# A change to a kernel

A Trainium2 kernel in raw Bass. Each change is traced through the code before it is run; then its result is given, and at the end why.

## The inputs

From the reference program:

~~~python
D_MODEL = 1024
BATCH = 1
SEQ = 256
DEPTH = 2
N_MIXERS = 2
N_Q_HEADS = 8
N_KV_HEADS = 2
HEAD_DIM = D_MODEL // N_Q_HEADS
Q_PER_KV = N_Q_HEADS // N_KV_HEADS
ROT_DIM = HEAD_DIM // 4
ROPE_THETA = 500000.0
WINDOW = 128
BLOCK = 128
D_RNN = 3 * D_MODEL // 2
N_RNN_BLOCKS = 16
RNN_BLOCK_W = D_RNN // N_RNN_BLOCKS
CONV_W = 4
CONV_LEFT = 2
LRU_C = 8.0
D_FF = 4 * D_MODEL
DN_ALPHA = (2.0 * DEPTH) ** 0.25
DN_BETA = (8.0 * DEPTH) ** -0.25
LN_EPS = 1e-5
ADA_INIT = 0.5
N_ATTN_LAYERS = (DEPTH + N_MIXERS - 1) // N_MIXERS
N_RNN_LAYERS = DEPTH // N_MIXERS
DEPTH_2 = 1
GRID_W = 64
CTX_LEN = 256
D_HY = D_MODEL // 4
D_HG = D_MODEL // 2
D_FN = D_MODEL // 4
D_MIX = D_HY + D_HG + D_FN
HY_ORDER = 2
HY_SHORT_CONV = 3
HY_BANDS = 16
HY_EMB_DIM = 1 + 2 * HY_BANDS
HY_FILTER_HIDDEN = 64
HY_DECAY_TARGET = 1e-2
HY_FAST_DECAY_PCT = 0.3
HY_SLOW_DECAY_PCT = 1.5
D_HY_PROJ = (HY_ORDER + 1) * D_HY
HG_HEAD_DIM = 128
HG_HEADS = D_HG // HG_HEAD_DIM
HG_CHUNK = 64
FN_GROUPS = 4
def setup_inputs(seed=0):
    out = dict(first_inputs(seed))
    for name, value in second_inputs(seed + 1).items():
        if name != "x":
            out[name + "_2"] = value
    return out
def setup_inputs(seed=0):
    import zlib
    import numpy as np
    out = dict(_drawn_inputs(seed))
    spreads = {}
    factors = {'attn_sinks': 8.0,
     'rnn_conv_b': 3.234,
     'rnn_b_a': 31.35,
     'rnn_b_x': 27.615,
     'ctx_2': 25.58,
     'c_ctx_2': 8.0,
     'hy_conv_b_2': 4.297,
     'hy_filt_b1_2': 2.976,
     'hy_filt_b2_2': 2.761,
     'hy_bias_2': 2.977,
     'hg_norm_g_2': 2.816,
     'fn_b_2': 8.0,
     'fn_norm_g_2': 2.697,
     'hy_filt_freq_2': 2.799,
     'hy_norm_g_2': 4.267}
    for name, (base, spread) in spreads.items():
        noise = np.random.default_rng([zlib.crc32(name.encode()), seed]).standard_normal(out[name].shape)
        drawn = base * np.exp(spread * noise) if base else spread * noise
        out[name] = __import__('jax').numpy.asarray(drawn.astype(out[name].dtype))
    for name, factor in factors.items():
        out[name] = (out[name] * factor).astype(out[name].dtype)
    return out
~~~

## The kernel

This version passes the check below. Parts that the changes do not touch are left out, as marked.

~~~python
import collections
import math
import numpy as np
import concourse.bass as bass
from concourse import mybir
F32 = mybir.dt.float32
F32R = mybir.dt.float32r
U32 = mybir.dt.uint32
I32 = mybir.dt.int32
ALU = mybir.AluOpType
ACT = mybir.ActivationFunctionType
AX = mybir.AxisListType.X
D, S, P = 1024, 256, 128
# ... lines 14 to 16 left out
NE = 16
# ... lines 18 to 22 left out
RING = 6
# ... lines 24 to 28 left out
def _cols(spec):
    at, out = 0, {}
    for name, n in spec:
        out[name] = (at, at + n)
        at += n
    return out, at
# ... lines 35 to 41 left out
T2COL, T2N = _cols([("dc", 512), ("ds", 512), ("ic", 512), ("is", 512), ("flc", 512), ("fls", 512),
                    ("fcc", 128), ("fcs", 128), ("lmask", 1024), ("iota", 16), ("zf", 256), ("decf", 512), ("decb", 512)])
W_QKV, W_ATT, W_MLP0, W_RNN, W_MLP1, W_IN2, W_OUT2, W_MOE, W_END = 0, 12, 20, 84, 132, 196, 224, 232, 424
# ... lines 45 to 48 left out
RNN_AT = {key: W_RNN + n for n, key in enumerate(RNN_SEQ)}
A2_TURNS = ((0,), (1, 12), (2,), (3, 13), (4, 14), (5, 15), (6, 7), ())
A2_ORDER = [8, 9, 10, 11] + [c for turn in A2_TURNS for c in turn] + list(range(16, 24))
ADA_COL = [2 * j for j in range(48)] + [96 + 2 * j for j in A2_ORDER]
POOL_PIECES = (1, 6, 11)
MOD_FIRST, MOD_LN0, MOD_LN1, MOD_LN2, MOD_CTX, MOD_POS, MOD_MOE = range(7)
MOE_SEQ = [(0, "g", n) for n in range(4)] + [(0, "u", n) for n in range(4)]
# ... lines 56 to 61 stand in the diff
    mlp = "ww" + "wawaww" * 8
    pieces = lambda chunks: "".join(2 * c for c in chunks)
    order = pieces("a" * 8 + "w" * 6 + "a" * 8 + "wa" * 4 + mlp)
    for b in range(NB):
        order += "aa" + "ww" * (b < 14) + "w" * (b >= 3)
    mlp = "ww" + "".join("w" + "a" * (len(turn) > 0) + "w" + "a" * (len(turn) > 1) + "ww" for turn in A2_TURNS)
# ... lines 68 to 70 left out
    for piece in range(2 * N_CHUNKS):
        kind = "p" if piece in POOL_PIECES else order[piece]
        out.append((kind, n[kind]))
        n[kind] += 1
    assert n["w"] == W_END
    return out
STREAM = stream_order()
# ... lines 78 to 96 stand in the diff
    act dve pool
    lam_abs lam_exp silu_c silu_c2 silu_cc ones
    t2 x_high x_low x_add x_next
    qk_out rope_mm rope_ps qk v_out score_mm sc smax exp prob pt_mm pt pv_mm ot
    mean_mm xc sq var_mm root
    relu relu2 h_high h_low
    xp gt xcv gate_mm gate_ps gates ti_read tl scan gelu y_gated
    f_sig sin_mm sin_arg sin filt_mm hs kf_mm kf v_val kc kct_mm kct st_mm st
    q_sig q_out zp g_sig g_out fz conv_done
# ... lines 106 to 112 stand in the diff
        self.nc = nc
        self.total = 53208
        self.base = (nc.sbuf_base + 31) // 32 * 32
        self.at = 0
        view, rounded, place = self.view, self.rounded, self.place
        PS = self.PS = nc.alloc_psum_tensor("ps", [P, 8, 512], F32)
        kt = lambda ap, n=KT: ap.rearrange("p (k t) -> p k t", k=n)
        self.kt = kt
        self.ring = view("ring", place(RING * HALF), RING * HALF)
        self.WH = rounded("w_high", place(SLOTS * HALF), SLOTS * HALF)
        self.WL = rounded("w_low", place(SLOTS * HALF), SLOTS * HALF)
        self.X = kt(view("x", place(2048), 2048))
        aT1, aT2, aC = place(2048), place(2048), place(2048)
        self.T1, self.T2 = kt(view("t_one", aT1, 2048)), kt(view("t_two", aT2, 2048))
        self.CB = view("cond", aC, 2048).rearrange("p (a n) -> p a n", a=2)
        self.MOD = view("mod", place(160), 160)
        self.PAR = view("par", place(PN), PN)
        self.RPAR = view("rpar", place(RN), RN, BW)
        self.ident = view("ident", place(P), P)
        self.ONES = view("ones", place(P), P)
        aM = place(384)
        self.MISC = view("misc", aM, 384)
        self.RS = view("rs", place(512), 512)
        aKF = place(2048)
        self.KF = view("kf", aKF, 2048)
        place(P)
        aX, aXL = place(4096), place(4096)
        self.XH = rounded("x_high", aX, 4096).rearrange("p (s k t) -> p s k t", s=2, k=KT)
        self.XL = rounded("x_low", aXL, 4096).rearrange("p (s k t) -> p s k t", s=2, k=KT)
        aB = self.at
# ... lines 143 to 151 left out
        self.ada_halves = [view("ada_half", aT1 + 1024 * j, 1024) for j in range(2)]
# ... lines 153 to 160 left out
        self.H1 = tuple(rounded("h1_" + n, aB + m * 1024, 1024).rearrange("p (a n) -> p a n", a=2) for m, n in enumerate(("high", "low")))
# ... lines 162 to 171 left out
        self.GT, self.Y = pbt("gt", aB, 4096, NB), pbt("y", aT1, 4096, NB)
# ... lines 173 to 188 left out
        self.HS = view("hs", aT1, 1024).rearrange("p (o b c) -> p o b c", o=2, b=2)
        self.HD = view("hd", aT1 + 1024, 1024).rearrange("p (o b c) -> p o b c", o=2, b=2)
# ... lines 191 to 208 left out
        self.QKP = ((self.QP, self.KP), (view("qp", aT1 + 512, 1024), view("kp", aTab2 + T2COL["decf"][0], 1024)))
# ... lines 210 to 214 left out
        self.ONEHOT = view("onehot", aB + 7168, 2 * CAP).rearrange("p (b s) -> p b s", b=2)
        self.SCAT = view("scat", aB + 8448, 1280).rearrange("p (i t) -> p i t", i=5)
        self.ROUT = view("rout", aB + 9728, 1024)
        self.MTAB = view("moe_tab", aB + 10752, MN)
        self.SGe, self.HE = (view(n, aX + 5120 + m * 1024, 1024).rearrange("p (a n) -> p a n", a=2) for m, n in enumerate(("sge", "he")))
# ... lines 220 to 225 stand in the diff
        return a
    def view(self, name, a, n, p=P):
        assert a + n <= self.total
        lo = a // 8 * 8
        return self.nc.alloc_sbuf_tensor_at(f"{name}_{lo}_{n}", [p, a + n - lo], F32, offset=self.base + 4 * lo)[:, a - lo:]
# ... lines 231 to 244 left out
    def piece(self, c):
# ... lines 246 to 252 left out
class Order:
    def __init__(self, engine, own):
        self.engine, self.own, self.sem, self.counts = engine, own, None, {}
    def __call__(self, op, *a, inc=None, **k):
        if self.sem is not None:
            self.engine.wait_ge(self.sem, self.counts[self.sem])
        self.sem = inc or self.own
        self.counts[self.sem] = self.counts.get(self.sem, 0) + 1
        return op(*a, **k).then_inc(self.sem, 1)
def load_program(nc, m, s, arrived, stream, moe, outT):
    sp = nc.sync
    groups = {}
    for c in range(2 * N_CHUNKS):
        if c >= RING:
            kind, n = STREAM[c - RING]
            if kind == "w" and WHOLE[n]:
                sp.wait_ge(s.used, n + 1)
            elif kind == "w":
                sp.wait_ge(s.w_low, split_upto(n + 1))
            elif kind == "a":
                sp.wait_ge(s.ada, n + 1)
            else:
                sp.wait_ge(s.ada_pool, n + 1)
        if c < N_STATIC:
            sp.dma_start(m.piece(c), stream[c]).then_inc(arrived[c % RING], 16)
            continue
# ... lines 279 to 289 stand in the diff
        sp.dma_start(outT[:, 4 * half:4 * half + 4, :], m.X[:, 4 * half:4 * half + 4, :]).then_inc(s.out, 16)
    sp.wait_ge(s.out, 32)
def tensor_program(nc, m, s, arrived):
    pe, PS = nc.tensor, m.PS
    def mm(out, stationary, moving, start, stop):
        return pe.matmul(out, stationary, moving, start=start, stop=stop, skip_group_check=True)
    def mm3(out, left, right, start, stop):
        mm(out, left[0], right[0], start, False)
        mm(out, left[0], right[1], False, False)
        return mm(out, left[1], right[0], False, stop)
    def weight(w, lo, n=P, p=P):
        return m.high(w, lo, n, p), m.low(w, lo, n, p)
    def pair(hl, *ix):
        return hl[0][ix], hl[1][ix]
    def out_tile(w, out, src, x_low=None, order=range(KT)):
        pe.wait_ge(s.w_low, split_upto(w + 1))
        for k in order:
            if x_low is not None and k % 2 == 0:
                pe.wait_ge(s.x_low, x_low + k // 2)
            ins = mm3(out, weight(w, k * P), pair(src, slice(None), k), k == order[0], k == order[-1])
        ins.then_inc(s.used, 1)
    def whole(w):
        c = W_AT[w]
        pe.wait_ge(arrived[c % RING], 16 * (c // RING + 1))
        return m.piece(c)
    def second_product(w, src_half, first, p=P):
        pe.wait_ge(s.w_low, split_upto(w + 1))
        for k in range(KT):
            ins = mm3(PS[:, 4 + k // 2, (k % 2) * 256:(k % 2 + 1) * 256], weight(w, k * P, P, p), src_half, first and k % 2 == 0, False)
        ins.then_inc(s.used, 1)
    XIN = (m.XH[:, 0], m.XL[:, 0])
    pe.wait_ge(s.ones, 1)
    for n2 in range(5):
        bank = n2 % 2
        if n2 >= 2:
            pe.wait_ge(s.qk_out, n2 - 1)
        for j in range(2):
            out_tile(W_QKV + 2 * n2 + j, PS[:, bank, j * 256:(j + 1) * 256], XIN, x_splits(MOD_FIRST) + 1 if n2 == 0 and j == 0 else None)
# ... lines 328 to 332 left out
        mm(PS[0:32, 2 + bank, :], m.tab("roper", 32), m.QK[0:32, 2 * n2:2 * n2 + 2, :], True, True).then_inc(s.rope_mm, 1)
    pe.wait_ge(s.qk_out, 5)
    for half in range(2):
        w = W_QKV + 10 + half
        pe.wait_ge(s.w_low, split_upto(w + 1))
        for b in range(2):
            for k in range(4):
                kk = 4 * half + k
                ins = mm3(PS[:, b, 0:256], pair(XIN, slice(None), kk, slice(b * P, (b + 1) * P)), weight(w, k * 256, 256), kk == 0, kk == KT - 1)
        ins.then_inc(s.used, 1)
# ... lines 343 to 373 left out
    def project(w0, src, order=range(KT), there=None):
        for n2 in range(4):
            for j in range(2):
                w = w0 + 2 * n2 + j
                out = PS[:, 4 + n2, j * 256:(j + 1) * 256]
                if there is None or w > w0:
                    out_tile(w, out, src, None, order)
                    continue
                pe.wait_ge(s.w_low, split_upto(w + 1))
                for k in order:
                    pe.wait_ge(s.mix_low, there[k])
                    ins = mm3(out, weight(w, k * P), pair(src, slice(None), k), k == order[0], k == order[-1])
                ins.then_inc(s.used, 1)
    pe.wait_ge(s.ot, 4)
    for n in range(KT):
        piece = whole(W_ATT + n)
        for k in range(KT):
            ins = mm(PS[:, 4 + n // 2, (n % 2) * 256:(n % 2 + 1) * 256], piece[:, k * P:(k + 1) * P], m.OT[:, k, :], k == 0, k == KT - 1)
        ins.then_inc(s.used, 1)
    def layer_norm(r):
        for k in range(KT):
            pe.wait_ge(s.x_add, 8 * r + k + 1)
# ... lines 396 to 408 left out
    def mlp(w0, t0, turns, x_low):
        for i in range(turns):
# ... lines 411 to 416 left out
            for a in range(2):
                pe.wait_ge(s.h_low, 2 * t + a + 1)
                for j in range(2):
                    second_product(w0 + 8 * i + 4 + 2 * a + j, pair(m.H1, slice(None), a, slice(j * 256, (j + 1) * 256)), t % 8 == 0 and a == 0 and j == 0)
# ... lines 421 to 423 left out
    def z_of(b):
        bank = b % 2
        if b >= 2:
            pe.wait_ge(s.gt, b - 1)
        for j in range(2):
            piece = whole(RNN_AT["z", b, j])
# ... lines 430 to 433 left out
            ins.then_inc(s.used, 1)
# ... lines 435 to 445 left out
    def out_of(b):
        piece = whole(RNN_AT["o", b, 0])
# ... lines 448 to 450 left out
        ins.then_inc(s.used, 1)
# ... lines 452 to 490 left out
    for t in range(8):
        bank = t % 4
# ... lines 493 to 500 left out
        ins.then_inc(s.used, 1)
# ... lines 502 to 504 left out
    for half in range(4):
# ... lines 506 to 512 left out
        ins.then_inc(s.used, 1)
# ... lines 514 to 529 left out
        ins = pe.transpose(PS[:, 4 + n // 4, (n % 4) * P:(n % 4 + 1) * P], m.KC[:, n // 2, (n % 2) * P:(n % 2 + 1) * P], m.ident)
# ... lines 531 to 544 left out
    def levels():
# ... lines 546 to 577 left out
        for half in range(2):
            ins = mm(PS[:, 6 + half, :], m.ONES, m.QP[:, half * 512:(half + 1) * 512], True, True)
        ins.then_inc(s.sum_mm, 1)
        yield
    def hyena_and_fourier():
        for o in range(2):
# ... lines 584 to 596 left out
            for r, tb in enumerate(("dc", "ds")):
# ... lines 598 to 604 left out
            for n in range(2):
                for r, tb in enumerate(("ic", "is")):
# ... lines 607 to 615 left out
        for b in range(2):
            for n in range(2):
                for r, tb in enumerate(("fcc", "fcs")):
# ... lines 619 to 623 left out
        for n in range(2):
            for r, tb in enumerate(("flc", "fls")):
# ... lines 626 to 648 left out
    for b in range(2):
        for k in range(KT):
            ins = mm(PS[:, 4 + b, 0:NE], m.T2[:, k, b * P:(b + 1) * P], m.par("rw", k * NE, NE), k == 0, k == KT - 1)
# ... lines 652 to 673 left out
        ins = mm(PS[:, 2, b * P:(b + 1) * P], m.ONES, m.DIAG[:, b, :], True, True)
# ... lines 675 to 680 left out
    def other_tokens():
        for k in range(KT):
            pe.wait_ge(s.xg_low, 4 if k < 4 else k + 1)
            for b in range(2):
                ins = mm(PS[:, 4 + k % 4, 0:CAP - 256], m.XT[:, b, k * P:(k + 1) * P], m.ONEHOT[:, b, 256:CAP], b == 0, b == 1)
            ins.then_inc(s.xg_mm, 1)
    def hidden(p, kind, n):
        w = MOE_AT[p, kind, n]
        pe.wait_ge(s.w_low, split_upto(w + 1))
        for a, tile in enumerate(tiles_of(p)):
            for k in (2 * n, 2 * n + 1):
                if p == 0 and kind == "g" and a == 0 and k % 2 == 0:
                    pe.wait_ge(s.xg_low, n + 1)
                slots = slice(tile * P, (tile + 1) * P)
                ins = mm3(PS[:, (0 if kind == "g" else 2) + a, :], (m.XGH[:, k, slots], m.XGL[:, k, slots]), weight(w, (k % 2) * 512, 512), k == 0, k == KT - 1)
        ins.then_inc(s.used, 1)
# ... lines 697 to 706 stand in the diff
            pe.wait_ge(s.cw, 1)
        for n in range(4):
            hidden(p, "u", n)
    def turn(p):
        for a in range(len(tiles_of(p))):
            pe.wait_ge(s.h, tiles_upto(p - 1) + a + 1)
            for k in range(4):
# ... lines 714 to 749 stand in the diff
    for r in range(4):
        scatter(3, r)
    square_sums(SQ_END, m.MEAN, m.T2, KT)
def scalar_program(nc, m, s, arrived, cvec, par, rpar, xT, tab, ident_d, gw, ctxT, posT, tab2, fpar, moe_tab):
    act, PS = nc.scalar, m.PS
    op = Order(act, s.act)
    split = [0]
    def A(out, in_, func, inc=None, **k):
        op(act.activation, out, in_, func, inc=inc, **k)
    def high_upto(w):
        while split[0] < split_upto(min(w, W_END)):
            n = SPLIT[split[0]]
            c = W_AT[n]
            act.wait_ge(arrived[c % RING], 16 * (c // RING + 1))
            if split[0] >= SLOTS:
                act.wait_ge(s.used, SPLIT[split[0] - SLOTS] + 1)
            A(m.high(n), m.piece(c), ACT.Copy, s.w_high)
            split[0] += 1
# ... lines 768 to 774 left out
    A(m.CB[:, 0, :], m.CB[:, 0, :], ACT.Silu, s.silu_c)
# ... lines 776 to 778 left out
    for n, piece in enumerate(POOL_PIECES):
        half = m.ada_halves[n % 2]
        act.wait_ge(s.ada_pool, n + 1)
        A(half, half, ACT.Copy, s.ada_half, accum_out=m.MOD[:, piece:piece + 1])
    act.wait_ge(s.in_par, 16)
    def modulated(n, s_=0):
        for p in range(4):
            act.wait_ge(s.t2, 4 * n + p + 1)
            A(m.XH[:, s_, 2 * p:2 * p + 2, :], m.T2[:, 2 * p:2 * p + 2, :], ACT.Copy, s.x_high)
# ... lines 788 to 794 left out
        A(dst, src, ACT.Sqrt, s.root, scale=scale, bias=m.par(eps))
    modulated(MOD_FIRST)
    high_upto(4)
    for n2 in range(5):
        high_upto(min(W_QKV + 2 * n2 + 5, W_ATT))
        act.wait_ge(s.used, W_QKV + 2 * n2 + 2)
        A(m.QK[:, 2 * n2:2 * n2 + 2, :], PS[:, n2 % 2, :].rearrange("p (n t) -> p n t", n=2), ACT.Copy, s.qk_out)
    high_upto(W_ATT)
    act.wait_ge(s.in_c2, 16)
    A(m.CB[:, 1, :], m.CB[:, 1, :], ACT.Silu, s.silu_c2)
    act.wait_ge(s.used, W_ATT)
    A(m.VT, PS[:, 0:2, 0:256], ACT.Copy, s.v_out)
# ... lines 807 to 814 left out
    def attend(n):
        g, b = batches[n]
        act.wait_ge(s.pt_mm, n + 1)
        A(m.PT[:, n % 2, :, :, :], PS[:, 6:8, :].rearrange("p b (h k q) -> p (b h) k q", h=2, k=2), ACT.Copy, s.pt)
        act.wait_ge(s.pv_mm, n + 1)
        A(m.OT[:, 4 * g:4 * g + 4, b * P:(b + 1) * P], PS[:, n, :].rearrange("p (h q) -> p h q", h=4), ACT.Copy, s.ot)
# ... lines 821 to 825 left out
    high_upto(W_MLP0 + 4)
    def mlp(w0, t0, turns):
        for i in range(turns):
            t, w = t0 + i, w0 + 8 * i
            high_upto(w + 5)
            for a in range(2):
                act.wait_ge(s.used, w + 2 * a + 2)
# ... lines 833 to 836 left out
                A(m.H1[0][:, a, :], m.R2[:, a, :], ACT.Copy, s.h_high)
                high_upto(w + 7)
            high_upto(w + 12)
# ... lines 840 to 846 left out
    def z_of(b):
        bank = b % 2
        act.wait_ge(s.used, RNN_AT["z", b, 1] + 1)
# ... lines 850 to 853 left out
        A(m.XP[:, bank, 2:258], PS[0:BW, bank, 0:256], ACT.Copy)
        A(m.GT[:, b, :], PS[0:BW, bank, 256:512], ACT.Copy, s.gt)
    def gates_of(b):
        g, j, par = (b // 2) % 2, b % 2, b % 2
        act.wait_ge(s.gate_mm, b + 1)
        for d in range(2):
# ... lines 860 to 867 left out
            A(m.AA[:, g, j, d, :], m.TA[:, par, d, :], ACT.Exp, s.gates if d else None, scale=m.cs2[:, cc:cc + 1], bias=m.cs2[:, cc:cc + 1])
    def scan_pair(gi):
        g, pair = gi % 2, slice(2 * gi, 2 * gi + 2)
        A(m.TL[:, g, :, :, :], m.TL[:, g, :, :, :], ACT.Sqrt, s.tl, scale=0.25)
        A(m.GT[:, pair, :], m.GT[:, pair, :], ACT.Gelu_apprx_tanh, s.gelu)
# ... lines 873 to 892 left out
    def rms_rows(src, n, sq, norm, eps_count, ready, sums=None):
        for k in range(0, n, 2):
            if ready is not None:
                act.wait_ge(ready[0], ready[1] + k * ready[2] // 2)
            A(sq[:, k:k + 2, :], src[:, k:k + 2, :], ACT.Square, s.sq)
        root(eps_count, m.RSTD, m.VAR if sums is None else sums, 1.0 / norm, "eps6")
# ... lines 899 to 912 left out
    def filters(step):
# ... lines 914 to 917 left out
        elif step >= 6:
            o = step - 6
            for r in range(2):
                act.wait_ge(s.kf_mm, 2 * o + r + 1)
                A(m.KFv[:, o, r, :, :], PS[:, 4 + 2 * o + r, :].rearrange("p (f c) -> p f c", f=2), ACT.Copy, s.kf)
    filters_after = {1: (0,), 2: (1,), 3: (2,), 4: (3,), 5: (4, 5), 6: (6, 7)}
    for t in range(8):
        high_upto(W_IN2 + t + 4)
        act.wait_ge(s.used, W_IN2 + t + 1)
        A(m.Fg[:, t, :], PS[:, t % 4, :], ACT.Sigmoid, s.f_sig)
        for step in filters_after.get(t, ()):
            filters(step)
    high_upto(W_IN2 + 15)
    act.wait_ge(s.used, W_IN2 + 12)
    for b in range(4):
        A(m.Vv[:, b, :], PS[:, 4 + b, :], ACT.Copy, s.v_val)
    w = W_IN2 + 12
    for n in range(2):
        high_upto(w + 2 * n + 5)
        act.wait_ge(s.used, w + 2 * n + 2)
        A(m.SG[:, n, :], PS[:, n, :], ACT.Sigmoid, s.q_sig)
    for n in range(3):
        high_upto(w + 4 + 2 * n + 5)
        act.wait_ge(s.used, w + 4 + 2 * n + 2)
        A(m.ZP[:, 2 * n:2 * n + 2, 1:257], PS[:, 2 + n % 2, :].rearrange("p (n t) -> p n t", n=2), ACT.Copy, s.zp)
    act.wait_ge(s.kct_mm, 1)
    for b in range(4):
        A(m.KCT[:, 4 * b:4 * b + 4, :], PS[:, 4 + b, :].rearrange("p (n d) -> p n d", n=4), ACT.Copy, s.kct)
    act.wait_ge(s.st_mm, 1)
    A(m.ST[:, :, :], PS[:, 4:6, :].rearrange("p b (n v) -> p (b n) v", n=4), ACT.Copy, s.st)
    for n in range(2):
        high_upto(w + 10 + 2 * n + 5)
        act.wait_ge(s.used, w + 10 + 2 * n + 2)
        act.wait_ge(s.q_out, 2)
        A(m.SG[:, n, :], PS[:, n, :], ACT.Sigmoid, s.g_sig)
    high_upto(W_OUT2 + 4)
    act.wait_ge(s.used, W_OUT2)
    A(m.FZ[:, :, :], PS[:, 3, :].rearrange("p (n t) -> p n t", n=2), ACT.Copy, s.fz)
    h4 = lambda ap: ap.rearrange("p (h t) -> p h t", h=4)
    A(h4(m.PF), m.Fg[:, 0:4, 0:S], ACT.Copy, s.pf_set)
    act.wait_ge(s.sb_set, 1)
    A(h4(m.SBk), m.Fg[:, 4:8, 0:S], ACT.Copy, s.pf_set)
    def levels():
# ... lines 961 to 973 left out
        for h in range(4):
            act.wait_ge(s.out_copy, 2 + h)
            A(m.MXS[0][:, 2 + h:3 + h, :], m.T1[:, 2 + h:3 + h, :], ACT.Copy, s.mix_high)
    def hyena_and_fourier():
        for o in range(2):
# ... lines 979 to 981 left out
            A(m.VT2[:, :, :], PS[:, 0, :].rearrange("p (b c) -> p b c", b=2), ACT.Copy, s.vt2)
# ... lines 983 to 991 left out
        for r in range(2):
            A(m.FA[:, r, :], PS[:, r, :], ACT.Copy, s.fa)
# ... lines 994 to 996 left out
        A(m.FY[:, :, :], PS[:, 2, :].rearrange("p (n t) -> p n t", n=2), ACT.Copy, s.fy)
# ... lines 998 to 1008 left out
    A(m.MXS[0][:, 0:2, :], m.T1[:, 0:2, :], ACT.Copy, s.mix_high)
    A(m.MXS[0][:, 6:8, :], m.T1[:, 6:8, :], ACT.Copy, s.mix_high)
    high_upto(W_MOE)
    rms_rows(m.X, KT, m.T2, D, 9, (s.x_add, 34, 2))
# ... lines 1013 to 1015 left out
    for b in range(2):
        A(PR[:, b, :], PS[:, 4 + b, 0:NE], ACT.Exp, s.rexp, bias=st[:, b:b + 1], accum_out=st[:, 2 + b:3 + b])
    for b in range(2):
        act.wait_ge(s.xt_mm, b + 1)
        A(m.XT[:, b, :], PS[:, 2 * b:2 * b + 2, :].rearrange("p c n -> p (c n)"), ACT.Copy, s.xt)
    for r in range(4):
        act.wait_ge(s.xg_mm, r + 1)
        A(m.XGH[:, 2 * r:2 * r + 2, 0:256], PS[:, 4 + r, :].rearrange("p (k s) -> p k s", k=2), ACT.Copy, s.xg_high)
        high_upto(W_MOE + r + 1)
# ... lines 1025 to 1041 stand in the diff
    for k in range(KT):
# ... lines 1043 to 1059 stand in the diff
    op = Order(pool, s.pool)
    op(pool.memset, m.ONES, 1.0, inc=s.ones)
    pool.wait_ge(s.silu_c, 1)
    for n, c in enumerate(POOL_PIECES):
        pool.wait_ge(arrived[c % RING], 16 * (c // RING + 1))
        if n >= 2:
            pool.wait_ge(s.ada_half, n - 1)
        op(pool.tensor_tensor, m.ada_halves[n % 2], m.piece(c), m.CB[:, 0, :], ALU.mult, inc=s.ada_pool)
# ... lines 1068 to 1078 left out
    pool.wait_ge(s.used, W_OUT2)
# ... lines 1080 to 1082 left out
    op(pool.memset, m.PBk, 1.0, inc=s.pb_set)
# ... lines 1084 to 1093 left out
        op(pool.tensor_tensor, right(kp), right(m.KBx), right(m.PBk), ALU.mult, inc=s.kp)
def vector_program(nc, m, s, arrived):
    vv, PS = nc.vector, m.PS
    op = Order(vv, s.dve)
    low, ada = [0], [0]
    def low_upto(w):
        while low[0] < split_upto(min(w, W_END)):
            n = SPLIT[low[0]]
            vv.wait_ge(s.w_high, low[0] + 1)
            op(vv.tensor_tensor, m.low(n), m.piece(W_AT[n]), m.high(n).bitcast(F32), ALU.subtract, inc=s.w_low)
            low[0] += 1
    def modulation(junk, conds=((0, 0),), only=range(2), last=True):
        for j in only:
            c = ADA_AT[2 * ada[0] + j]
            vv.wait_ge(arrived[c % RING], 16 * (c // RING + 1))
            for n, (v, off) in enumerate(conds):
                col = ADA_COL[ada[0]] + off + j
                op(vv.tensor_tensor_reduce, junk, m.piece(c), m.CB[:, v, :], 1.0, 0.0, ALU.mult, ALU.add, m.MOD[:, col:col + 1],
# ... lines 1112 to 1114 left out
    def bias(a, n, name, j):
        op(vv.tensor_tensor, m.MOD[:, a:a + n], m.MOD[:, a:a + n], m.par(name, j, n), ALU.add)
# ... lines 1117 to 1122 left out
    def low_part(n, p, s_):
        vv.wait_ge(s.x_high, x_splits(n) + p + 1)
        k = slice(2 * p, 2 * p + 2)
        op(vv.tensor_tensor, m.XL[:, s_, k, :], m.T2[:, k, :], m.XH[:, s_, k, :].bitcast(F32), ALU.subtract, inc=s.x_low)
    def add_branch(n, y, g):
        op(vv.scalar_tensor_tensor, m.X[:, n, :], y, g, m.X[:, n, :], ALU.mult, ALU.add, inc=s.x_add)
    def project(w0, gcols):
        for n2 in range(4):
            low_upto(min(w0 + 2 * n2 + 5, W_MOE))
            vv.wait_ge(s.used, w0 + 2 * n2 + 2)
            for j in range(2):
                n = 2 * n2 + j
                add_branch(n, PS[:, 4 + n2, j * 256:(j + 1) * 256], gcols[:, n:n + 1])
    def evacuate(w_end, gcols):
        vv.wait_ge(s.used, w_end)
        for n in range(KT):
            add_branch(n, PS[:, 4 + n // 2, (n % 2) * 256:(n % 2 + 1) * 256], gcols[:, n:n + 1])
# ... lines 1140 to 1142 left out
    def layer_norm(r, n_root, scale, shift, nxt_alpha):
# ... lines 1144 to 1147 left out
        for k in range(0, KT, 2):
            op(vv.tensor_tensor, m.T1[:, k:k + 2, :], m.X[:, k:k + 2, :], mean.unsqueeze(1).broadcast_to([P, 2, S]), ALU.subtract, inc=s.xc)
# ... lines 1150 to 1152 left out
        if scale is not None:
            op(vv.tensor_scalar, combo[:, 40:48], m.MOD[:, scale:scale + 8], 1.0, None, ALU.add)
            op(vv.tensor_tensor, gm, lg, combo[:, 40:48], ALU.mult)
            op(vv.tensor_tensor, bm, lb, combo[:, 40:48], ALU.mult)
            op(vv.tensor_tensor, bm, bm, m.MOD[:, shift:shift + 8], ALU.add)
# ... lines 1158 to 1160 left out
        if scale is not None:
# ... lines 1162 to 1167 left out
    def modulate_norm(n, xnorm, gname, shift, scale, s_=0):
        sc2 = m.combo[:, 0:8]
        op(vv.tensor_scalar, sc2, m.MOD[:, scale:scale + 8], 1.0, None, ALU.add)
        op(vv.tensor_tensor, sc2, sc2, m.par(gname, 0, 8), ALU.mult)
        return modulated(n, xnorm, sc2, m.MOD[:, shift:shift + 8], s_)
# ... lines 1173 to 1176 left out
    op(vv.tensor_tensor, t1, t0, lam, ALU.min, inc=s.lam_abs)
# ... lines 1178 to 1195 left out
        modulation(m.junk, only=[n for n in range(2) if 2 * j + n not in POOL_PIECES])
# ... lines 1197 to 1212 left out
        op(vv.tensor_tensor, qk, qk, rt, ALU.add, inc=s.qk)
# ... lines 1214 to 1245 left out
    for n2 in range(4):
        modulation(m.junk)
        vv.wait_ge(s.used, W_ATT + 2 * n2 + 2)
# ... lines 1249 to 1252 left out
    def conditions():
        col = ADA_COL[ada[0]]
# ... lines 1255 to 1299 left out
    def gates_of(b):
        g, j = (b // 2) % 2, b % 2
        AA, W2 = m.AA[:, g, j, :, :], m.W2[:, g, j, :, :]
        vv.wait_ge(s.gates, b + 1)
        op(vv.scalar_tensor_tensor, W2, m.TI[:, j, :, :], 1.0, m.XCV[:, b % 4, :].unsqueeze(1).broadcast_to([BW, 2, S]), ALU.add, ALU.mult, inc=s.ti_read)
        op(vv.scalar_tensor_tensor, W2, AA, 1.0, W2, ALU.add, ALU.mult)
    def scan_pair(gi):
# ... lines 1307 to 1312 left out
        pair = slice(2 * gi, 2 * gi + 2)
# ... lines 1314 to 1400 left out
    def context(step):
        if step == 0:
            vv.wait_ge(s.used, W_IN2 + 12)
# ... lines 1404 to 1436 left out
    vv.wait_ge(s.used, W_OUT2)
# ... lines 1438 to 1455 left out
    def levels():
# ... lines 1457 to 1482 left out
        op(vv.tensor_tensor, m.KP, m.Q, m.SBk, ALU.mult, inc=s.out_q)
# ... lines 1484 to 1489 left out
        for h in range(4):
            hs = slice(h * S, (h + 1) * S)
# ... lines 1492 to 1494 left out
            to_output(h + 1, slice(2 + h, 3 + h))
    def hyena_and_fourier():
        for o in range(2):
# ... lines 1498 to 1506 left out
            op(vv.tensor_tensor, m.YSp[:, 0, :], m.M1, m.M2, ALU.subtract)
# ... lines 1508 to 1535 left out
    to_output(5, slice(0, 2))
    to_output(6, slice(6, 8))
    bias(128, 16, "ada_b2", 32)
    project(W_OUT2, m.MOD[:, 112:120])
    rms_rows(9, m.X[:, :, :], m.T1[:, :, :])
    modulate_norm(MOD_MOE, m.T1, "n2g", 120, 128)
    ROUT = m.ROUT
# ... lines 1543 to 1547 left out
    def first_max(val, n, onehot, top, tmp, inc=None):
# ... lines 1549 to 1553 left out
        op(vv.tensor_tensor, onehot, tmp, top.unsqueeze(2).broadcast_to([P, 2, n]), ALU.is_equal, inc=inc)
    vv.wait_ge(s.rlogit, 1)
    op(vv.tensor_reduce, st[:, 0:2], PS[:, 4:6, 0:NE], AX, ALU.max)
# ... lines 1557 to 1559 left out
    op(vv.tensor_tensor, PR, PR, st[:, 4:6].unsqueeze(2).broadcast_to([P, 2, NE]), ALU.mult)
    op(vv.tensor_tensor, SE, PR, m.par("rb", 0, 16).unsqueeze(1).broadcast_to([P, 2, NE]), ALU.add)
    g4 = ROUT[:, 64:96].rearrange("p (g e) -> p g e", e=4)
    pairs = [(g4[:, :, 0:4:2], g4[:, :, 1:4:2]), (g4[:, :, 0:2], g4[:, :, 2:4]), (g4[:, :, 0:2], g4[:, :, 3:1:-1])]
    for j, (one, two) in enumerate(pairs):
        op(vv.tensor_tensor, GT2, one, two, ALU.add)
# ... lines 1566 to 1581 left out
    op(vv.scalar_tensor_tensor, key, PS[:, 6, 0:4], 4.0, iota4, ALU.mult, ALU.subtract)
# ... lines 1583 to 1588 left out
    place = ROUT[:, 832:840].rearrange("p (b g) -> p b g", b=2)
    op(vv.scalar_tensor_tensor, base, rank, 1.0, rank, ALU.min, ALU.add)
    op(vv.scalar_tensor_tensor, place, base.unsqueeze(1).broadcast_to([P, 2, 4]), float(P), PS[:, 6, 4:12].rearrange("p (b g) -> p b g", b=2), ALU.mult, ALU.add)
    op(vv.tensor_tensor, place, place, GO, ALU.mult)
    op(vv.tensor_reduce, dest, place, AX, ALU.add)
# ... lines 1594 to 1597 left out
    first_max(ML, NE, EX, st[:, 34:36], TM)
    op(vv.scalar_tensor_tensor, ML, EX, -3e30, ML, ALU.mult, ALU.add)
    first_max(ML, NE, E2, st[:, 36:38], TM)
# ... lines 1601 to 1604 left out
    op(vv.tensor_tensor, EX, EX, st[:, 40:42].unsqueeze(2).broadcast_to([P, 2, NE]), ALU.mult)
    for b in range(2):
        op(vv.tensor_reduce, ROUT[:, 848 + 4 * b:852 + 4 * b], EX[:, b, :].rearrange("p (g j) -> p j g", g=4), AX, ALU.add, inc=s.comb_w if b else None)
    for r in range(4):
        vv.wait_ge(s.xg_high, r + 1)
        op(vv.tensor_tensor, m.XGL[:, 2 * r:2 * r + 2, 0:256], PS[:, 4 + r, :].rearrange("p (k s) -> p k s", k=2), m.XGH[:, 2 * r:2 * r + 2, 0:256].bitcast(F32), ALU.subtract, inc=s.xg_low)
        low_upto(W_MOE + r + 1)
    vv.wait_ge(s.db_mm, 1)
    for i in range(5):
        op(vv.tensor_scalar, m.SCAT[:, i, :], PS[:, 2, 0:256], m.mtab("mine")[:, i:i + 1], None, ALU.is_equal, inc=s.scat)
# ... lines 1615 to 1660 stand in the diff
    for k in range(KT):
        op(vv.tensor_scalar, m.X[:, k, :], m.T1[:, k, :], m.par("fing", k), None, ALU.mult, inc=s.final)
def build(nc, stream, xT, ctxT, posT, cvec, par, rpar, fpar, ident_d, tab, tab2, moe_tab, gw, moe, outT):
    m = Mem(nc)
    s = Sems(*[nc.alloc_semaphore(n) for n in Sems._fields])
# ... lines 1666 to 1671 left out
def tables():
# ... lines 1673 to 1698 left out
    blk = lambda m: m.reshape(2, P, S).transpose(1, 0, 2).reshape(P, 512)
    out["dc"], out["ds"] = blk(np.cos(th)), blk(np.sin(th))
    out["ic"], out["is"] = blk(np.cos(th).T / 256.0), blk(np.sin(th).T / 256.0)
    fl = 2 * np.pi * (np.outer(t, t) % S) / S
    out["flc"], out["fls"] = blk(np.cos(fl) / 16.0), blk(np.sin(fl) / 16.0)
# ... lines 1704 to 1709 left out
    out["decf"] = blk(dec)
    decb = dec.copy()
    decb[0] = 0.0
    out["decb"] = blk(decb)
# ... lines 1714 to 1732 left out
def kernel(**inputs):
    import concourse.bacc as bacc
    from concourse.bass_utils import run_bass_kernel_spmd as run
    I = {k: np.asarray(v) for k, v in inputs.items()}
# ... lines 1737 to 1764 left out
    rnn = np.stack([rnn_in[b, j] if kind == "z" else rnn_out[b] for kind, b, j in RNN_SEQ])
# ... lines 1766 to 1770 left out
    for e in range(NE):
# ... lines 1772 to 1778 left out
    stream = np.stack([weights[n] if kind == "w" else next(adas) for kind, n in STREAM[:N_STATIC]])
# ... lines 1780 to 1807 left out
~~~

## The check

Each version is built for the chip and then run in the instruction-level simulator with its race detector on. The run must end, and the outputs must be finite and agree with the reference within bounds. A version can fail by a data race, a semaphore race, a deadlock, NaN or inf, wrong values, a read of memory that it has not written, or a refusal by the build. The simulator fills memory that was never written with NaN and refuses most reads of bytes that still belong to an earlier tile.

## Change 1, to the kernel above

~~~diff
--- before.py
+++ after.py
@@ -56,6 +56,9 @@
 for _p in range(16):
     MOE_SEQ += [(q, kind, n) for q, kind in ((_p + 1, "g"), (_p, "d"), (_p + 1, "u")) if q < 16 for n in range(4)]
 MOE_AT = {key: W_MOE + n for n, key in enumerate(MOE_SEQ)}
+EXPERTS = ((0, 0), (1, 0), (1, 1), (1, 2), (0, 1), (1, 3), (2, 0), (2, 1), (0, 2), (2, 2), (2, 3), (3, 0), (0, 3), (3, 1), (3, 2), (3, 3))
+SCATTERS = {7: 1, 12: 2, 14: 0}
+SCATTER_ORDER = (1, 2, 0, 3)
 MCOL, MN = _cols([("tri", 128), ("slot", CAP), ("mine", 5)])
 SQ_LN, SQ_CTX, SQ_POS, SQ_HY, SQ_FN, SQ_MOE, SQ_END = (0, 4, 8, 16), 12, 20, 24, 25, 26, 30
 def stream_order():
@@ -78,19 +81,22 @@
 W_AT = [c for c, (kind, _) in enumerate(STREAM) if kind == "w"]
 ADA_AT = [c for c, (kind, _) in enumerate(STREAM) if kind != "w"]
 WHOLE = [W_ATT <= w < W_MLP0 or W_RNN <= w < W_MLP1 for w in range(W_END)]
+for _p in range(16):
+    WHOLE[MOE_AT[_p, "d", 3]] = EXPERTS[_p][0] > 0
 SPLIT = [w for w in range(W_END) if not WHOLE[w]]
 def x_splits(n):
     return 4 * (n - (n > MOD_LN1))
 def split_upto(w):
     return w - sum(WHOLE[:w])
 X_MOE = 40
-Y_BANK = (4, 4, 6, 4)
 def tiles_of(p):
-    return (0, 1) if p < 4 else (p // 4 + 1,)
+    return group_tiles(EXPERTS[p][0])
+def group_tiles(i):
+    return (0, 1) if i == 0 else (i + 1,)
+def singles_upto(p):
+    return sum(EXPERTS[q][0] > 0 for q in range(p + 1))
 def tiles_upto(p):
     return sum(len(tiles_of(q)) for q in range(p + 1))
-def y_at(i):
-    return 0 if i == 0 else i % 2
 Sems = collections.namedtuple("Sems", """
     x_pos in_rnn in_c in_par in_x in_att in_c2 in_cc in_gw in_late in_filt in_sel out
     w_high w_low used ada ada_pool ada_half
@@ -106,7 +112,7 @@
     pf_set sb_set pb_set kp qp level_mm level_upd picked out_q out_mm out_sq out_copy sum_mm out_rt mix_high mix_low
     hy_tr vt2 dft_mm dft inv_mm yv mixed fa_mm fa fl_mm fy fn_mm fnz
     rlogit rmax rexp go cnt order onehot diag comb_w cw_mm cw db_mm scat xt_mm xt xg_mm xg_high xg_low
-    sig silu h ht_mm e_high e_low y_out sc_mm final
+    silu h ht_mm e_high e_whole e_low y_out y_add sc_mm final
 """)
 class Mem:
     def __init__(self, nc):
@@ -220,6 +226,7 @@
         self.HB = tuple(rounded("he_" + n, a, 1024).rearrange("p (a k s) -> p a k s", a=2, k=4) for n, a in (("high", aX + 7168), ("low", aC)))
         self.DIAG = view("diag", aC + 1024, 256).rearrange("p (b t) -> p b t", b=2)
         self.YE = view("y_experts", aKF, 2048).rearrange("p (a d) -> p a d", a=2)
+        self.HW, self.YS = view("he_whole", aT1, 128), view("y_single", aT1 + 1024, 1024)
     def place(self, n):
         a = self.at
         self.at += n
@@ -279,11 +286,11 @@
         place, kind, n = MOE_SEQ[c - N_STATIC]
         if c == N_STATIC:
             sp.wait_ge(s.order, 1)
-        if place % 4 == 0 and (kind, n) == ("g", 0):
-            i = place // 4
+        i, j = EXPERTS[place]
+        if j == 0 and (kind, n) == ("g", 0):
             groups[i] = nc.values_load(m.ROUT[0:1, 824 + i:825 + i].bitcast(I32), engines=[mybir.EngineType.SP], min_val=0, max_val=NG - 1,
                                        skip_runtime_bounds_check_because="the vector engine clamps it to 0 to 3")
-        row = groups[place // 4] * 48 + (12 * (place % 4) + 4 * "gud".index(kind) + n)
+        row = groups[i] * 48 + (12 * j + 4 * "gud".index(kind) + n)
         sp.dma_start(m.piece(c), moe[row]).then_inc(arrived[c % RING], 16)
     for half in range(2):
         sp.wait_ge(s.final, 4 * half + 4)
@@ -697,10 +704,15 @@
     def gate(p, first, last):
         if first == 0 and p > 0:
             pe.wait_ge(s.silu, tiles_upto(p - 1))
+            if EXPERTS[p][0] == 0:
+                if p == 4:
+                    pe.wait_ge(s.y_out, 2)
+                else:
+                    pe.wait_ge(s.y_add, p // 2 - 2)
         for n in range(first, last):
             hidden(p, "g", n)
-            if p >= 5 and p % 4 == 1:
-                scatter(p // 4 - 1, n)
+            if p in SCATTERS:
+                scatter(SCATTERS[p], n)
     def up(p):
         if p == 0:
             pe.wait_ge(s.scat, 5)
@@ -714,36 +726,57 @@
                 ins = pe.transpose(PS[:, 2 + a, k * P:(k + 1) * P], m.HE[:, a, k * P:(k + 1) * P], m.ident)
             ins.then_inc(s.ht_mm, 1)
     def down(p):
-        i, j = p // 4, p % 4
-        if j == 0 and i > 0:
-            pe.wait_ge(s.y_out, (0, 2, 2, 3)[i])
+        i, j = EXPERTS[p]
+        if j == 0 and i >= 2:
+            pe.wait_ge(s.y_out, i + 1)
         for n in range(4):
             w = MOE_AT[p, "d", n]
+            if i > 0 and n == 3:
+                piece = whole(w)
+                pe.wait_ge(s.e_whole, singles_upto(p))
+                for half in range(2):
+                    ins = mm(PS[:, 4 + half, :], m.HW, piece[:, half * 512:(half + 1) * 512], False, j == 3)
+                ins.then_inc(s.used, 1)
+                continue
             pe.wait_ge(s.w_low, split_upto(w + 1))
             for a in range(len(tiles_of(p))):
                 if n == 0:
                     pe.wait_ge(s.e_low, tiles_upto(p - 1) + a + 1)
                 for half in range(2):
-                    ins = mm3(PS[:, Y_BANK[i] + 2 * a + half, :], pair(m.HB, slice(None), a, n), weight(w, half * 512, 512), j == 0 and n == 0, j == 3 and n == 3)
+                    if i == 0:
+                        bank, start, stop = (6 + half, 1 + 2 * half)[a], n == 0, n == 3
+                    else:
+                        bank, start, stop = 4 + half, j == 0 and n == 0, False
+                    ins = mm3(PS[:, bank, :], pair(m.HB, slice(None), a, n), weight(w, half * 512, 512), start, stop)
             ins.then_inc(s.used, 1)
     def scatter(i, r):
-        tiles = tiles_of(4 * i)
-        pe.wait_ge(s.y_out, i + 2)
-        if r >= 2 or i > 0:
-            pe.wait_ge(s.x_add, X_MOE + 8 * i + 2 * (r - 2) + 2)
+        at = SCATTER_ORDER.index(i)
+        if i == 0:
+            pe.wait_ge(s.y_add, 6)
+        else:
+            pe.wait_ge(s.y_out, i + 2)
+            if i < 3:
+                pe.wait_ge(s.y_add, 2 * i)
+        if r >= 2 or at > 0:
+            pe.wait_ge(s.x_add, X_MOE + 8 * at + 2 * (r - 2) + 2)
         for d in (2 * r, 2 * r + 1):
-            for a, tile in enumerate(tiles):
-                ins = mm(PS[:, 1 + 2 * (r % 2), (d % 2) * 256:(d % 2 + 1) * 256], m.YE[:, y_at(i) + a, d * P:(d + 1) * P], m.SCAT[:, tile, :], a == 0, a == len(tiles) - 1)
+            out, blk = PS[:, 6 + r % 2, (d % 2) * 256:(d % 2 + 1) * 256], slice(d * P, (d + 1) * P)
+            if i == 0:
+                mm(out, m.YE[:, 0, blk], m.SCAT[:, 0, :], True, False)
+                ins = mm(out, m.YE[:, 1, blk], m.SCAT[:, 1, :], False, True)
+            else:
+                ins = mm(out, m.YS[:, blk], m.SCAT[:, i + 1, :], True, True)
         ins.then_inc(s.sc_mm, 1)
     gate(0, 0, 4)
     up(0)
     other_tokens()
     for p in range(NE):
         if p < NE - 1:
-            gate(p + 1, 0, 1)
+            head = 1 if EXPERTS[p + 1][0] == 0 else 2
+            gate(p + 1, 0, head)
         turn(p)
         if p < NE - 1:
-            gate(p + 1, 1, 4)
+            gate(p + 1, head, 4)
         down(p)
         if p < NE - 1:
             up(p + 1)
@@ -1025,17 +1058,27 @@
     def signs(p):
         for a in range(len(tiles_of(p))):
             act.wait_ge(s.used, MOE_AT[p, "g", 3] + 1)
-            A(m.SGe[:, a, :], PS[:, a, :], ACT.Sigmoid, s.sig)
+            if p > 0:
+                act.wait_ge(s.h, tiles_upto(p - 1))
+            A(m.SGe[:, a, :], PS[:, a, :], ACT.Silu, s.silu)
     def turned(p):
+        quarters = 4 if EXPERTS[p][0] == 0 else 3
         for a in range(len(tiles_of(p))):
             act.wait_ge(s.ht_mm, tiles_upto(p - 1) + a + 1)
-            A(m.HB[0][:, a, :, :], PS[:, 2 + a, :].rearrange("p (k s) -> p k s", k=4), ACT.Copy, s.e_high)
-    def results(i):
-        act.wait_ge(s.used, MOE_AT[4 * i + 3, "d", 3] + 1)
-        if i >= 2:
-            act.wait_ge(s.sc_mm, 4 * (i - 1))
-        for a in range(len(tiles_of(4 * i))):
-            A(m.YE[:, y_at(i) + a, :], PS[:, Y_BANK[i] + 2 * a:Y_BANK[i] + 2 * a + 2, :].rearrange("p c n -> p (c n)"), ACT.Copy, s.y_out)
+            A(m.HB[0][:, a, 0:quarters, :], PS[:, 2 + a, 0:quarters * P].rearrange("p (k s) -> p k s", k=quarters), ACT.Copy, s.e_high)
+        if quarters == 3:
+            A(m.HW, PS[:, 2, 3 * P:4 * P], ACT.Copy, s.e_whole)
+    def results(p):
+        i, j = EXPERTS[p]
+        if (i, j) == (0, 0):
+            act.wait_ge(s.used, MOE_AT[p, "d", 3] + 1)
+            A(m.YE[:, 0, :], PS[:, 6:8, :].rearrange("p c n -> p (c n)"), ACT.Copy, s.y_out)
+            A(m.YE[:, 1, :].rearrange("p (c n) -> p c n", c=2), PS[:, 1:4:2, :], ACT.Copy, s.y_out)
+        elif i > 0 and j == 3:
+            act.wait_ge(s.used, MOE_AT[p, "d", 3] + 1)
+            if i >= 2:
+                act.wait_ge(s.sc_mm, 4 * (i - 1))
+            A(m.YS, PS[:, 4:6, :].rearrange("p c n -> p (c n)"), ACT.Copy, s.y_out)
     high_upto(W_MOE + 8)
     signs(0)
     high_upto(W_MOE + 12)
@@ -1043,17 +1086,14 @@
         act.wait_ge(s.xg_mm, 4 + k + 1)
         A(m.XGH[:, k, 256:CAP], PS[:, 4 + k % 4, 0:CAP - 256], ACT.Copy, s.xg_high)
     for p in range(NE):
-        w = MOE_AT.get((p + 1, "g", 0), W_END)
-        high_upto(w + (5 if p < 4 else 3))
+        w = MOE_AT[p, "d", 0] - 4
+        high_upto(w + 5)
         turned(p)
         if p < NE - 1:
-            high_upto(w + (8 if p < 4 else 6))
+            high_upto(w + 8)
             signs(p + 1)
-            high_upto(w + 10)
-        if p % 4 == 3:
-            results(p // 4)
-        if p < 4:
-            high_upto(w + 12)
+        high_upto(w + 12)
+        results(p)
     rms_rows(m.X, KT, m.T2, D, 10, (s.x_add, X_MOE + 26, 2), m.MEAN)
 def pool_program(nc, m, s, arrived):
     pool = nc.gpsimd
@@ -1615,46 +1655,57 @@
     vv.wait_ge(s.cw_mm, 1)
     CW = ROUT[:, 864:884]
     op(vv.tensor_copy, CW, PS[:, 3, 0:20], inc=s.cw)
-    def gates(p):
-        for a in range(len(tiles_of(p))):
-            vv.wait_ge(s.sig, tiles_upto(p - 1) + a + 1)
-            op(vv.tensor_tensor, m.SGe[:, a, :], m.SGe[:, a, :], PS[:, a, :], ALU.mult, inc=s.silu)
     def products(p):
         vv.wait_ge(s.used, MOE_AT[p, "u", 3] + 1)
         for a, tile in enumerate(tiles_of(p)):
-            op(vv.scalar_tensor_tensor, m.HE[:, a, :], m.SGe[:, a, :], CW[:, 4 * tile + p % 4:4 * tile + p % 4 + 1], PS[:, 2 + a, :], ALU.mult, ALU.mult, inc=s.h)
+            vv.wait_ge(s.silu, tiles_upto(p - 1) + a + 1)
+            if p > 0:
+                vv.wait_ge(s.ht_mm, tiles_upto(p - 1))
+            col = 4 * tile + EXPERTS[p][1]
+            op(vv.scalar_tensor_tensor, m.HE[:, a, :], m.SGe[:, a, :], CW[:, col:col + 1], PS[:, 2 + a, :], ALU.mult, ALU.mult, inc=s.h)
     def turned(p):
+        quarters = 4 if EXPERTS[p][0] == 0 else 3
         for a in range(len(tiles_of(p))):
             vv.wait_ge(s.e_high, tiles_upto(p - 1) + a + 1)
-            op(vv.tensor_tensor, m.HB[1][:, a, :, :], PS[:, 2 + a, :].rearrange("p (k s) -> p k s", k=4), m.HB[0][:, a, :, :].bitcast(F32), ALU.subtract, inc=s.e_low)
+            op(vv.tensor_tensor, m.HB[1][:, a, 0:quarters, :], PS[:, 2 + a, 0:quarters * P].rearrange("p (k s) -> p k s", k=quarters),
+               m.HB[0][:, a, 0:quarters, :].bitcast(F32), ALU.subtract, inc=s.e_low)
+    def sums(p):
+        if EXPERTS[p][0] == 0 and EXPERTS[p][1] > 0:
+            vv.wait_ge(s.used, MOE_AT[p, "d", 3] + 1)
+            vv.wait_ge(s.y_out, 2)
+            op(vv.tensor_tensor, m.YE[:, 0, :], m.YE[:, 0, :], PS[:, 6:8, :].rearrange("p c n -> p (c n)"), ALU.add, inc=s.y_add)
+            two = m.YE[:, 1, :].rearrange("p (c n) -> p c n", c=2)
+            op(vv.tensor_tensor, two, two, PS[:, 1:4:2, :], ALU.add, inc=s.y_add)
     def results(i, r):
-        vv.wait_ge(s.sc_mm, 4 * i + r + 1)
+        vv.wait_ge(s.sc_mm, 4 * SCATTER_ORDER.index(i) + r + 1)
         for d in (2 * r, 2 * r + 1):
-            add_branch(d, PS[:, 1 + 2 * (r % 2), (d % 2) * 256:(d % 2 + 1) * 256], m.MOD[:, 136 + d:137 + d])
-    low_upto(W_MOE + 8)
-    gates(0)
+            add_branch(d, PS[:, 6 + r % 2, (d % 2) * 256:(d % 2 + 1) * 256], m.MOD[:, 136 + d:137 + d])
     low_upto(W_MOE + 12)
     products(0)
     for k in range(KT):
         vv.wait_ge(s.xg_high, 4 + k + 1)
         op(vv.tensor_tensor, m.XGL[:, k, 256:CAP], PS[:, 4 + k % 4, 0:CAP - 256], m.XGH[:, k, 256:CAP].bitcast(F32), ALU.subtract, inc=s.xg_low)
     for p in range(NE):
-        w = MOE_AT.get((p + 1, "g", 0), W_END)
+        w = MOE_AT[p, "d", 0] - 4
+        back = SCATTERS.get(p + 1)
         if p > 0:
-            low_upto(w + (4 if p < 4 else 1))
+            low_upto(w + 3)
             products(p)
-        low_upto(w + (5 if p < 4 else 3))
+        low_upto(w + 4)
+        if back is not None:
+            results(back, 0)
+        low_upto(w + 5)
+        if back is not None:
+            results(back, 1)
         turned(p)
-        if p < NE - 1:
-            for r in range(4):
-                low_upto(w + 3 + r)
-                if p >= 4 and p % 4 == 0:
-                    results(p // 4 - 1, r)
-            if p < 4:
-                low_upto(w + 8)
-            gates(p + 1)
-            if p < 4:
-                low_upto(w + 12)
+        low_upto(w + 6)
+        if back is not None:
+            results(back, 2)
+        low_upto(w + 7)
+        if back is not None:
+            results(back, 3)
+        low_upto(w + 12)
+        sums(p)
     for r in range(4):
         results(3, r)
     rms_rows(10, m.X[:, :, :], m.T1[:, :, :])
~~~

### Trace

1. The diff, hunk by hunk.
- `EXPERTS`, `SCATTERS`, `SCATTER_ORDER`: a new expert order. Group 0 (two tiles) sits at p = 0, 4, 8, 12, and one-tile groups fill the rest.
- `WHOLE[MOE_AT[_p, "d", 3]]` for one-tile experts; `tiles_of`, `singles_upto`; `Y_BANK` and `y_at` go.
- Semaphores: `sig` goes, `e_whole` and `y_add` come.
- `HW` (128 words at aT1) and `YS` (1024 words at aT1+1024).
- Loader: `groups[i]`, and the row from `EXPERTS`.
- PE `gate`, `down`, `scatter` and the main loop: banks 0 to 7, waits on `silu`, `y_out`, `y_add`, `e_whole`, `x_add`, `sc_mm`.
- ACT `signs`, `turned`, `results` and the split bounds.
- DVE: `gates` removed; `products`, `turned`, `sums`, `results`, and the low bounds.

2. Loader and stream. `MOE_SEQ` is g(0), u(0), then g(p+1), d(p), u(p+1). The PE consumes gate(p+1), down(p), up(p+1), so `used` still counts in weight order. Row: `groups[i] * 48 + 12 * j`. Groups 1, 2 and 3 first appear at p = 1, 6, 11 with j = 0, so `groups[i]` is set before use. A whole d(p,3) stays in the ring until `used`, which the loader waits for under `WHOLE[n]`. The piece sharing its slot is g(p+2,1), consumed after down(p). This is sound.

3. For p = 15, `w = MOE_AT[15,"d",0] - 4` is the start of u(15), and w+8 is W_END. The bounds fit. SLOTS is left out. Before turn(p), `products(p)` needs `low_upto(w + 3)`, that is g(p+1,2). After turn the PE goes on through gate(p+1) without waiting for ACT's `turned(p)`. No cycle shows.

4. Banks of group 0. `(6 + half, 1 + 2 * half)[a]` gives 6, 7 and 1, 3. down(0) waits for `e_low` of both tiles, so bank 3 has been read, and bank 1 was read before `h`. The next two-tile gate, p = 4, waits `y_out` 2; p = 8 waits `y_add` 2; p = 12 waits 4. `sums(4)` and `sums(8)` supply those. Every p+1 after a two-tile expert is a single, which touches banks 0 and 2 only. Closed by `pe.wait_ge(s.y_add, p // 2 - 2)`.

5. Scatters. gate(7) runs scatter(1): `y_out` 3 from results(5), `y_add` 2 from sums(4). gate(12) runs scatter(2): `y_out` 4, `y_add` 4. gate(14) runs scatter(0): `y_add` 6. The r = 0 wait at `at` = 1 is X_MOE+8-4+2 = X_MOE+6, the previous r = 2 on bank 6. down(8) into banks 6 and 7 follows `e_low` of p = 8, which DVE issues after results(1,3). `YS` is rewritten at p = 10 after `sc_mm` 4 and at p = 15 after `sc_mm` 8. Each count matches its producer.

6. Which waits cover the gathered tokens? In the printed `hidden`, the only wait on them is `if p == 0 and kind == "g" and a == 0 and k % 2 == 0: pe.wait_ge(s.xg_low, n + 1)`, covering slots 0:256. Under the old `tiles_of`, p = 1 to 3 used tiles 0 and 1, so slots 256 and up were first read at p = 4. Now `EXPERTS[1] = (1, 0)`, so p = 1 reads tile 2, `XGH` and `XGL[:, k, 256:384]`.

The writers run after `other_tokens`: ACT `A(m.XGH[:, k, 256:CAP], ..., s.xg_high)` and DVE `op(vv.tensor_tensor, m.XGL[:, k, 256:CAP], ..., inc=s.xg_low)`, k = 0 to 7, bringing `xg_low` from 4 to 12.

7. The PE runs gate(0), up(0), `other_tokens`, gate(1,0,2), turn(0), gate(1,2,4). `other_tokens` waits `4 if k < 4 else k + 1`; its last wait, at k = 7, is for `xg_low` 8, which covers columns k = 0 to 3. gate(1) n = 0, 1 reads k = 0 to 3, so the head is covered.

For n = 2, k = 4 and 5 are read; for n = 3, k = 6 and 7. Those need `xg_low` 9 to 12. The PE waits in between, apart from the smaller `w_low` counts that gate(1) waits for at n = 0 and 1, are:
- `silu` tiles_upto(0) = 2: ACT's signs(0), before ACT's xg loop.
- `w_low` for g(1,2) and g(1,3), weights W_MOE+10 and +11: finished by DVE's `low_upto(W_MOE + 12)`, before `products(0)` and the xg loop.
- turn(0): `s.h` 1 and 2, from `products(0)`, also before the loop.

None of these implies `xg_low` 9 or more. The first later wait that would is `e_low` in down(0), which is issued after gate(1,2,4). Each engine has its own instruction stream and, as the Trainium skill's overview says, the streams meet only through semaphores, so the matmul of gate(1) at n = 2 and the writes of `XGH`/`XGL[:, 4..7, 256:CAP]` are unordered. This missing wait is in the code whatever the timing.

8. A second place: `turned` on ACT now reads `PS[:, 2, 3 * P:4 * P]` into `HW` after the copy that increments `e_high`. DVE waits for the same `e_high` and then reads `PS[:, 2, 0:384]`. Both reads of bank 2 are released by one increment. The Trainium skill's PSUM page says ACT and DVE in one bank and quadrant collide even when both read, and at disjoint columns. On the chip this is a conflict; whether the race detector counts a read against a read is not shown.

9. Remaining places. `HW` for p is written after `ht_mm` of p, which follows the previous down on the PE, so its old reader has finished. `HE` waits `ht_mm`, `SGe` waits `h`. `HB` uses three quarters for singles, and down reads n = 0 to 2 of it. Banks 4 and 5 hold one group's sum at a time: down(6) waits `y_out` 3 and down(11) waits 4. `Silu` from PSUM to SBUF is legal on ACT. The home of `XT` is left out; `other_tokens` reads it before `ht_mm` of p = 1, so `HW` cannot overtake that read.

10. Weighing. The new order makes expert 1 a one-tile expert, while gate(1) lacks any wait for the last four columns of slots 256 and up. The PE read against the ACT and DVE writes is unordered on every schedule, and it comes before anything else found. Depending on timing the bytes might also be stale or unwritten, but a report of the missing order is likely. The bank 2 double read follows later and falls in the same class. The forecast is a data race.

Verdict before the run: it fails with a data race (chance of passing: 5 in 100).

### Result

The version failed with a data race.

~~~text
RaceCondition: Single-core race (core 0)
READ(xg_high_139) without proper synchronization with prior op WRITE(xg_high_139) which is Activation instruction #608, but this READ is only synchronized with Activation instructions through #607.
Prior Instruction I-4485 : ACT Activation wait:S[xg_high]>=8 out=[dt.float32r@xg_high_139_set+2816:[[5120, 128], [1, 384]]] in=[dt.float32@ps_set+2048:[[4096, 128], [1, 384]], 0, 1, 0] func=ActivationFunctionType.Copy  update:S[xg_high]++1
Current Instruction I-14849 :  PE Matmult wait:S[w_low]>=187 out=[dt.float32@ps_set:[[4096, 128], [1, 512]]] in=[dt.float32r@w_high_50_set+2048:[[4096, 128], [1, 512]], dt.float32r@xg_high_139_set+2816:[[5120, 128], [1, 128]]] start_tensor_calc=False stop_tensor_calc=False tile_size=(128, 128) tile_position=(0, 0) 
~~~

## Trying a fix

Step 7 found it: xg_high offset 2816 is 4 * 640 + 256, column k = 4, which Activation #608 writes; w_low 187 marks gate(1) at n = 2. A repair must supply xg_low 5 + k there. Step 8's unordered bank 2 reads are mended too: HW before e_high.

~~~diff
--- before.py
+++ after.py
@@ -697,4 +697,6 @@
         for a, tile in enumerate(tiles_of(p)):
             for k in (2 * n, 2 * n + 1):
+                if p == 1 and kind == "g":
+                    pe.wait_ge(s.xg_low, 4 + k + 1)
                 if p == 0 and kind == "g" and a == 0 and k % 2 == 0:
                     pe.wait_ge(s.xg_low, n + 1)
@@ -1066,7 +1068,7 @@
         for a in range(len(tiles_of(p))):
             act.wait_ge(s.ht_mm, tiles_upto(p - 1) + a + 1)
+            if quarters == 3:
+                A(m.HW, PS[:, 2, 3 * P:4 * P], ACT.Copy, s.e_whole)
             A(m.HB[0][:, a, 0:quarters, :], PS[:, 2 + a, 0:quarters * P].rearrange("p (k s) -> p k s", k=quarters), ACT.Copy, s.e_high)
-        if quarters == 3:
-            A(m.HW, PS[:, 2, 3 * P:4 * P], ACT.Copy, s.e_whole)
     def results(p):
         i, j = EXPERTS[p]
~~~

DVE raises xg_low for column k only after xg_high, so one wait orders both gathered copies before the matmul. Its producers need only other_tokens and products(0), both already free to run, so no cycle arises. With HW copied first, e_high releases the DVE read after both ACT reads. All counts stay as they were. The main risk is a later hidden fault, perhaps in left-out overlays at aT1 or the slot bounds. Chance of passing: 83 in 100.

The patched version passed the check.

The pass confirms the cause: with the wait for `xg_low`, no fault is left that the check sees; the patched version was not run on a chip. The patch cures the race and keeps the new expert order. For k = 0 to 3 the added wait is redundant. The producers named in the try also stand behind both engines' splits up to `W_MOE + 12`. `SLOTS` is left out, so the absence of a cycle rests on the run having ended. No run tested the `HW` hunk alone, so the runs do not show that the check needs it; on a chip it takes away the overlap of the two bank 2 reads that step 8 names.

## Why change 1 failed

The deciding rule is that engines meet only through semaphores, as the Trainium skill's architecture page says; a wait on other work of the same producer, ahead of the write, does not order that write. Before the change p = 1 to 3 used tiles 0 and 1. Tile 2 was first read at p = 4, after `down(0)` had waited for `e_low`, which DVE issues after its k loop. With the change, a chip could read bytes older than the write at p = 1; that was not run.

The trace in hindsight. The forecast was right, and step 7 decided it. Step 6's "The writers run after `other_tokens`" is too broad: `other_tokens` waits at k = 4 to 7 for `xg_low` 5 to 8, so the writers for k = 0 to 3 run before it ends, as step 7 counts. Step 8's second fault is not in the patched version, where the `HW` copy comes ahead of the one that raises `e_high`. The results do not settle whether the detector would have reported it: the first run stopped earlier, and the second no longer held it. Step 7 errs in naming `e_low` as the first later wait that would imply `xg_low` 9 or more. The `w_low` wait for d(0,0) at the head of `down(0)` comes before it, and DVE reaches that count only in `low_upto(w + 5)` at p = 0, after its k loop. Both waits follow gate(1), so the verdict is unchanged.

Step 1 lists `sc_mm` among the PE's waits, but the PE raises it, and ACT and DVE wait for it. Step 4's "touches banks 0 and 2 only" leaves out banks 4 and 5, which the one-tile `down` writes; neither holds group 0's sum, so its conclusion stands.

To carry over. When a reordering moves the first read of a buffer earlier, recount, for each slice, which wait on its last writer or on work ordered after that write, and at which value, still stands before the slice's first read.
